# A change to a kernel

A Trainium2 kernel in raw Bass. Each change is traced through the code before it is run; then its result is given, and at the end why.

## The inputs

From the reference program:

~~~python
D_MODEL = 1024
BATCH = 1
SEQ = 512
DEPTH = 1
DEC_BATCH = 8
DEC_SEQ = 4
PAST_LEN = 256
PAGE_SIZE = 128
HEAD_DIM = 64
NSA_HEADS = D_MODEL // 128
NSA_KV_HEADS = 2
DSA_HEADS = D_MODEL // 128
DSA_KV_HEADS = 2
N_NSA_KV = 6
CMP_BLOCK = 32
CMP_STRIDE = 16
CMP_HIDDEN = 2 * HEAD_DIM
SEL_BLOCK = 64
N_SEL = 16
WINDOW = 512
IDX_HEADS = 4
IDX_DIM = 64
DSA_TOPK_MAX = 256
ROPE_THETA = 10000.0
Q_BLOCK = 128
EPS = 1e-6
NEG = -1e30
FORCED_SCORE = 1e4
IN_WIDTHS = (
    NSA_HEADS * HEAD_DIM,
    N_NSA_KV * NSA_KV_HEADS * HEAD_DIM,
    NSA_HEADS * 3,
    NSA_HEADS * HEAD_DIM,
    DSA_HEADS * HEAD_DIM,
    2 * DSA_KV_HEADS * HEAD_DIM,
    IDX_HEADS * IDX_DIM,
    IDX_DIM,
    IDX_HEADS,
    DSA_HEADS * HEAD_DIM,
    2 * D_MODEL,
)
IN_TOTAL = sum(IN_WIDTHS)
kernel_name = 'nsa_dsa_gated_hybrid_step'
_drawn_inputs = setup_inputs
def setup_inputs(seed: int = 0) -> dict:
    key = jax.random.key(seed)
    ks = jax.random.split(key, 20)
    f32 = jnp.float32
    n_pages = PAST_LEN // PAGE_SIZE
    n_used = DEC_BATCH * n_pages
    n_pool = n_used + (n_used + 3) // 4
    wb = min(WINDOW, PAST_LEN)
    width = NSA_HEADS * HEAD_DIM
    def nrm(k, shape, s=1.0):
        return jax.random.normal(k, shape, f32) * s
    page_table = jax.random.permutation(ks[0], n_pool)[:n_used].reshape(DEC_BATCH, n_pages).astype(jnp.int32)
    return {
        'x_prompt': nrm(ks[1], (BATCH, SEQ, D_MODEL)),
        'x_sample': nrm(ks[2], (DEC_BATCH, DEC_SEQ, D_MODEL)),
        'cache_nsa_kv': nrm(ks[3], (DEPTH, n_pool, PAGE_SIZE, 4, NSA_KV_HEADS, HEAD_DIM)),
        'cache_dsa_kv': nrm(ks[4], (DEPTH, n_pool, PAGE_SIZE, 2, DSA_KV_HEADS, HEAD_DIM)),
        'cache_dsa_idx_k': nrm(ks[5], (DEPTH, n_pool, PAGE_SIZE, IDX_DIM)),
        'state_nsa_win_kv': nrm(ks[6], (DEPTH, DEC_BATCH, wb, 2, NSA_KV_HEADS, HEAD_DIM)),
        'page_table': page_table,
        'c_prompt': nrm(ks[7], (BATCH, D_MODEL)),
        'c_sample': nrm(ks[8], (DEC_BATCH, D_MODEL)),
        'norm_g': 1.0 + nrm(ks[9], (DEPTH, D_MODEL), 0.02),
        'w_ada': nrm(ks[10], (DEPTH, D_MODEL, 3 * D_MODEL), 0.5 * D_MODEL ** -0.5),
        'b_ada': nrm(ks[11], (DEPTH, 3 * D_MODEL), 0.01),
        'w_in': nrm(ks[12], (DEPTH, D_MODEL, IN_TOTAL), D_MODEL ** -0.5),
        'cmp_pe': nrm(ks[13], (DEPTH, 2, CMP_BLOCK, HEAD_DIM), 0.1),
        'cmp_w1': nrm(ks[14], (DEPTH, 2, CMP_BLOCK * HEAD_DIM, CMP_HIDDEN), (CMP_BLOCK * HEAD_DIM) ** -0.5),
        'cmp_w2': nrm(ks[15], (DEPTH, 2, CMP_HIDDEN, HEAD_DIM), CMP_HIDDEN ** -0.5),
        'w_up_nsa': nrm(ks[16], (DEPTH, width, D_MODEL), width ** -0.5),
        'w_up_dsa': nrm(ks[17], (DEPTH, DSA_HEADS * HEAD_DIM, D_MODEL), (DSA_HEADS * HEAD_DIM) ** -0.5),
        'w_out': nrm(ks[18], (DEPTH, D_MODEL, D_MODEL), D_MODEL ** -0.5),
        'final_g': 1.0 + nrm(ks[19], (D_MODEL,), 0.02),
    }
def setup_inputs(seed=0):
    import zlib
    import numpy as np
    out = dict(_drawn_inputs(seed))
    spreads = {}
    factors = {'cache_nsa_kv': 4.409,
     'cache_dsa_kv': 2.688,
     'cache_dsa_idx_k': 3.016,
     'norm_g': 2.921,
     'b_ada': 4.218,
     'cmp_pe': 8.0,
     'cmp_w1': 3.86,
     'cmp_w2': 3.099,
     'final_g': 2.84}
    for name, (base, spread) in spreads.items():
        noise = np.random.default_rng([zlib.crc32(name.encode()), seed]).standard_normal(out[name].shape)
        drawn = base * np.exp(spread * noise) if base else spread * noise
        out[name] = jnp.asarray(drawn.astype(out[name].dtype))
    for name, factor in factors.items():
        out[name] = (out[name] * factor).astype(out[name].dtype)
    return out
~~~

## The kernel

This version passes the check below. Parts that the changes do not touch are left out, as marked.

~~~python
import math
from contextlib import ExitStack
import concourse.bass as bass
from concourse import mybir
F32 = mybir.dt.float32
F32R = mybir.dt.float32r
I32 = mybir.dt.int32
ALU = mybir.AluOpType
ACT = mybir.ActivationFunctionType
AX = mybir.AxisListType
P = 128
D = 1024
KT = D // P
SEQ = 512
NSEQ, NEW = 8, 4
NS = NSEQ * NEW
TOK = SEQ + NS
# ... lines 18 to 20 left out
NT = 5
HD = 64
# ... lines 23 to 41 left out
STG = [0, 1, 0, 1, 2, 0]
# ... lines 43 to 45 left out
PLAIN, ROT, DSAQ = range(3)
# ... lines 47 to 64 left out
    for kind, n, e in (("mod", (4, 0), "a"), ("qi", 0, "a"), ("modT", (4, 0), "v"), ("qi", 1, "v"), ("ki", 0, "a"),
                       ("si", 0, "v")):
        add(1, kind, n, e)
    for kind, n, e in (("cmpT", 0, "v"), ("cmpT", 1, "a"), ("k", SLC, "a"), ("kn", SLC, "v"), ("ikT", 0, "a"),
                       ("ikT", 1, "v")):
# ... lines 70 to 82 left out
    for kind, n, e in (("qs", ROT, "v"), ("hid", 0, "a"), ("mod", (4, 1), "a"), ("ck", 0, "v"), ("modT", (4, 1), "v")):
# ... lines 84 to 88 left out
    for kind, n, e in (("qs", DSAQ, "v"), ("hid", 1, "a"), ("mod", (5, 0), "a"), ("cvp", 0, "v"), ("cvs", 0, "a"),
                       ("modT", (5, 0), "v")):
        add(4, kind, n, e)
    for kind, n, e in (("mod", (5, 1), "a"), ("selx", 0, "a"), ("selx", 1, "a"), ("modT", (5, 1), "v"),
                       ("grow", 0, "v"), ("grow", 1, "v"), ("k", WIN, "a"), ("kn", WIN, "v")):
# ... lines 94 to 130 left out
LAST_OF = {owner(u): i for i, u in enumerate(UNITS) if REAL[i]}
FIRST_OF = {w: min(i for i, u in enumerate(UNITS) if REAL[i] and owner(u) == w) for w in LAST_OF}
SAMPLE_OWNERS = [w for w in range(len(OWNERS)) if OWNERS[w][0] in "ND"]
# ... lines 134 to 147 stand in the diff
        LOADS.extend([("w", job, 0), *extra, ("w", job, 1)])
    LOADS.append(("w", 6, 0))
    LOADS.extend(("kv", b, T) for b, T in KV_ORDER)
    LOADS.append(("w", 6, 1))
    for job in range(7, len(JOBS)):
        weights(job)
_plan_loads()
TILES = (4, 0, 1, 2, 3)
# ... lines 156 to 168 stand in the diff
        return 2 + LOADS[i][2]
# ... lines 170 to 176 stand in the diff
        return 0 if LOADS[i][2] else THIRD_SLOT
    return i % SLOTS
def before_in_slot(i):
    return max((k for k in range(i) if slot(k) == slot(i)), default=None)
LOAD_AT = {key: i for i, key in enumerate(LOADS)}
# ... lines 182 to 188 left out
TAB = {}
def _table_columns():
    at = 0
# ... lines 192 to 197 left out
NTAB = _table_columns()
TAB_A = TAB["mrow"][0]
def tables():
# ... lines 201 to 219 left out
    s4, g, j, tt = p // 32, p % 32 // 16, p % 16 // 4, p % 4
    ks, kt = np.arange(NS) // NEW, np.arange(NS) % NEW
# ... lines 222 to 244 left out
def spread(ap, at, n):
    dims = [list(d) for d in ap.ap]
    return bass.AP(ap.tensor, ap.offset, dims[:at] + [[0, n]] + dims[at:])
def build(nc, a, o):
    ctx = ExitStack()
    with ctx:
        def sb(name, shape, dt=F32, st=ctx):
            return st.enter_context(nc.sbuf_tensor(name, shape, dt))
        def sem(name):
            return ctx.enter_context(nc.semaphore(name))
        tab = sb("tab", [P, NTAB])
        def tb(name, rows=P):
            return tab[0:rows, TAB[name][0]:TAB[name][1]]
        ident = tb("ident")
        hT = [sb(f"hT_{n}", [P, KT, TOK], F32R) for n in ("hi", "lo")]
        stage = [sb(f"stage{i}", [P, 2048]) for i in range(SLOTS)]
        whl = [[sb(f"w_{n}{i}", [P, 2, 512], F32R) for i in range(2)] for n in ("hi", "lo")]
        cT = sb("cT", [P, KT, 32])
        gateT = sb("gateT", [P, KT, 9])
        mS = sb("b_ada_merged_samples", [P, KT, 2 * NS])
        bada = mS[0:24, 0:2, :].rearrange("p k n -> p (k n)")
        mS = mS[:, :, 0:NS]
        gates = sb("gates", [P, NT, 24])
# ... lines 268 to 274 stand in the diff
        top8 = sb("top8", [P, 8])
        abc = ExitStack()
# ... lines 277 to 299 left out
        w2 = sb("cmp_w2", [P, 2, HD], F32, ab)
# ... lines 301 to 304 left out
        AB = sb("mod_AB", [P, 2, KT, 9], F32, ab)
        hS = sb("h_samples", [P, KT, NS], F32, ab)
# ... lines 307 to 320 left out
        oz = [sb(f"oz_{n}", [P, 8, TOK], F32R, oz_only) for n in ("hi", "lo")]
# ... lines 322 to 330 left out
        mT = [sb(f"mT_{n}", [P, KT, TOK], F32R, d) for n in ("hi", "lo")]
# ... lines 332 to 335 left out
        sumsT = [sb(f"h_sums_{n}", [P, 3, 4, 272], F32R, seven_only) for n in ("hi", "lo")]
# ... lines 337 to 341 left out
        xs = stg[:, :, :].rearrange("p a n -> p (a n)")[:, 0:NT * D].rearrange("p (t n) -> p t n", t=NT)
        mod = stg[:, 2, 0:2048]
# ... lines 344 to 352 left out
        iqz = qT[DSAQ][:, 0, :]
        iqa = qT[DSAQ][0:HD, 2, 0:P]
        gateS = sg2[:, :, :].rearrange("p a n -> p (a n)")[:, 0:2 * P]
        gate_p = zs[:, :, :].rearrange("p a n -> p (a n)")[:, 0:D].rearrange("p (k n) -> p k n", k=KT)
        mod_part = relu_d[:, 0, :]
        psum = ctx.enter_context(nc.psum_tensor("psum", [P, 8, 512], F32))
        bank = [psum[:, i, :] for i in range(8)]
        in_tab, in_tab2, in_c, in_small, in_w2, in_cached = sem("in_tab"), sem("in_tab2"), sem("in_c"), sem("in_small"), sem("in_w2"), sem("in_cached")
# ... lines 361 to 367 stand in the diff
        act_step, dve_step, pool_step = sem("act_step"), sem("dve_step"), sem("pool_step")
        zeroed = sem("zeroed")
        csilu, c_turned, cT_made = sem("csilu"), sem("c_turned"), sem("cT_made")
        small_made = sem("small_made")
# ... lines 372 to 378 stand in the diff
        aux_done, aux_act, aux_dve = sem("aux_done"), sem("aux_act"), sem("aux_dve")
        score_added = sem("score_added")
        sdots_weighted, sel_made = sem("sdots_weighted"), sem("sel_made")
        stored = {n: sem(f"stored_{n}") for n in ("idx", "kv", "dkv", "win", "old", "y")}
        s_done, masked, exped = sem("scores_done"), sem("masked"), sem("exped")
        r_made, scaled = sem("r_made"), sem("scaled")
        pt_done, pt_copied = sem("pt_done"), sem("pt_copied")
        pv_done, o_copied = sem("pv_done"), sem("o_copied")
        oS_laid, oS_turned = sem("oS_laid"), sem("oS_turned")
# ... lines 388 to 398 left out
        def arrived(eng, key):
            i = LOAD_AT[key]
            eng.wait_ge(loaded[slot(i)], 16 * sum(dmas_of(LOADS[k]) for k in range(i + 1) if slot(k) == slot(i)))
        def staged(key):
            if key[:2] == ("w", LAST):
                return w_last[:, key[2], :]
            return ring[slot(LOAD_AT[key])]
# ... lines 406 to 434 left out
        for kind, _ in G_JOBS:
            tiles = NT if kind == "y" else 4
# ... lines 437 to 469 left out
        def piece(n):
            job = max(j for j in range(len(JOBS)) if FIRST[j] <= n)
            q = n - FIRST[job]
            w = T_JOBS[JOBS[job][1]][1] if JOBS[job][0] == "T" else 512
            if job in BY_SEVEN:
                return ("w", job, OPERANDS[q][0]), OPERANDS[q][1], w
            return ("w", job, q // 2), q % 2, w
# ... lines 477 to 500 left out
        def split_views(n, which):
            key, half, w = piece(n)
            kind = JOBS[key[1]][0]
            dst, hi = w_part(which, n, w), w_part(0, n, w)
            if key[1] in BY_SEVEN:
                return [(dst, weights(*key[1:], half), hi)]
            if kind == "T" or kind == "y":
                return [(dst, staged(key)[:, 2 * w * half:2 * w * half + 2 * w], hi)]
            m = {"z": 64, "un": 256, "ud": 256}.get(kind, P)
            src = staged(key)[:, :].rearrange("p (k n) -> p k n", n=2 * m)[:, :, half * m:half * m + m]
            return [(dst.rearrange("p (k n) -> p k n", n=m), src, hi.rearrange("p (k n) -> p k n", n=m))]
        def blocks_of(job):
            return 2 if JOBS[job][0] in ("un", "ud") else 1
        def h_part(x, k):
            return x[:, k, 0:SEQ] if k < KT else x[:, :, SEQ:TOK]
        def h_flat(i, k):
            return (rope_b, relu_d)[i // 2 % 2][:, i % 2, :] if k < KT else hS[:, :, :]
# ... lines 518 to 574 left out
        block = ctx.enter_context(nc.Block())
        @block.sync
        def _(sp):
            sp.dma_start(c_raw[0:1, :], a["c_prompt"]).then_inc(in_c, 16)
            sp.dma_start(c_raw[1:9, :], a["c_sample"]).then_inc(in_c, 16)
            sp.dma_start(tab[:, 0:TAB_A], a["tables"][:, 0:TAB_A]).then_inc(in_tab, 16)
            sp.dma_start(ng8, a["norm_g"].rearrange("l (k p) -> (l k) p", p=P)).then_inc(in_small, 16)
            sp.dma_start(pe32, a["cmp_pe"][0].rearrange("s (i r) d -> (s i) (r d)", r=2)).then_inc(in_small, 16)
            sp.dma_start(bada, a["b_ada"].rearrange("l (r p) -> (l r) p", p=P)).then_inc(in_small, 16)
            sp.dma_start(pages[:, :], a["page_table"].rearrange("s n -> (s n)").rearrange("(a n) -> a n", a=1)).then_inc(in_pages, 16)
            page_of = {}
            def page(i):
                return sp.value_load(pages[0:1, i:i + 1], min_val=0, max_val=a["cache_nsa_kv"].shape[1] - 1)
# ... lines 588 to 594 stand in the diff
                    pg = bass.ds(page(n), 1)
                    if step == 0:
                        at = 4 * (n // 4) + 2 * (n % 2) + n // 2 % 2
                        sp.dma_start(cached[:, HD * at:HD * at + HD],
# ... lines 599 to 605 left out
            for i, key in enumerate(LOADS):
# ... lines 607 to 614 left out
                elif former is not None:
                    old = LOADS[former]
                    if old[0] == "w":
                        sp.wait_ge(lo_made, FIRST[old[1]] + pieces_of_load(*old[1:]))
                        if old[1] in SAMPLED:
                            sp.wait_ge(q_done, 2 * SAMPLED.index(old[1]) + old[2] + 1)
                    elif old[0] == "kv":
                        sp.wait_ge(pv_done, ORD[UNITS.index(("S", *old[1:]))] + 1)
                    elif old[0] == "cmpw":
# ... lines 624 to 633 stand in the diff
                    if job in ("un", "ud"):
                        w = a["w_up_nsa" if job == "un" else "w_up_dsa"][0]
                        for g in range(2):
                            sp.dma_start(st[64 * g:64 * g + 64, :].rearrange("p (j n) -> p j n", j=4),
                                         w[256 * g:256 * g + 256, 512 * c:512 * c + 512]
                                         .rearrange("(j d) n -> d j n", j=4)).then_inc(loaded[s], 16)
# ... lines 640 to 648 left out
                    if job == "z":
                        v = st[:, :].rearrange("p (k g n) -> p k g n", k=KT, g=2)
                        for g in range(2):
                            lo = at + 256 * g + P * e
                            sp.dma_start(v[:, :, g, :], w[:, lo:lo + P].rearrange("(k p) n -> p k n", p=P))\
                                .then_inc(loaded[s], 16)
                    elif job in ("mn", "md"):
                        sp.dma_start(st[:, :].rearrange("p (k n) -> p k n", k=KT),
                                     w[:, at + 256 * e:at + 256 * e + 256].rearrange("(k p) n -> p k n", p=P))\
                            .then_inc(loaded[s], 16)
                    else:
# ... lines 660 to 665 stand in the diff
                                 .rearrange("(k p) n -> p k n", p=P)).then_inc(loaded[s], 16)
                elif kind == "cmpw":
                    sp.dma_start(st[:, :].rearrange("p (i n) -> p i n", i=16),
                                 a["cmp_w1"][0][x].rearrange("(i p) n -> p i n", p=P)).then_inc(loaded[s], 16)
                else:
                    v = st[:, :].rearrange("p (n c) -> p n c", n=8)
                    if x == WIN:
                        sp.dma_start(v, a["state_nsa_win_kv"][0, 4 * e:4 * e + 4]
                                     .rearrange("s (h p) x g d -> p (s h) (x g d)", p=PAGE)).then_inc(loaded[s], 16)
# ... lines 675 to 679 left out
            for t in TILES:
                dst = o["y_s"].rearrange("s t n -> (s t) n") if t == 4 else o["y_p"][0, P * t:P * t + P]
# ... lines 682 to 690 left out
        def _(pool):
# ... lines 692 to 695 left out
            pool.memset(rT[:, :, R_PE[1]:R_ALL], 0.0).then_inc(zeroed, 1)
# ... lines 697 to 701 left out
                    .then_inc(stored[name], 16)
                pool.dma_start(sample, stg[0:NS, buf, 4 * 512 + m[0]:4 * 512 + m[1]]).then_inc(stored[name], 16)
# ... lines 704 to 720 stand in the diff
                                   a["state_nsa_win_kv"][0, :, NEW:PAST].rearrange("s w x g d -> s (w x g d)"))\
                        .then_inc(stored["old"], 16)
                for n in before_evac(job):
                    if n < POOL_SPLITS:
                        split_lo(n)
                c0, H = ROPED[job]
                for t in TILES:
                    r = rows(t)
                    n = NT * job + place(t)
                    dst = stg[0:r, STG[job], 512 * t + c0:512 * t + c0 + HD * H]
                    rb = rope_b[0:r, n % 2, 0:HD * H]
                    if t == 4 and job in BY_QUARTERS:
                        dst, rb = stg_quarters(STG[job]), rope_b[:, n % 2, 0:P]
# ... lines 734 to 785 left out
        def _(pe):
            mm = pe.matmul
# ... lines 788 to 793 left out
            for k in range(KT):
                last = pe.transpose(bank[5][:, 9 * k:9 * k + 9], rb_all[0:9, P * k:P * k + P], ident[0:9, 0:9])
            last.then_inc(c_turned, 1)
            pe.wait_ge(in_small, 48)
# ... lines 798 to 872 stand in the diff
                    left = mS
                    pe.wait_ge(mT_lo, 4 * e + 4)
# ... lines 875 to 952 left out
            def by_seven(job):
# ... lines 954 to 956 left out
                def product(q, out, moving, first, last):
                    left = [w_part(x, n + q, 512).rearrange("p (k n) -> p k n", k=4) for x in range(2)]
                    for k in range(4):
# ... lines 960 to 963 left out
                        for tile in range(2):
                            for x, m in ((0, 0), (1, 0), (0, 1)):
                                done = mm(out[:, tile, :], left[x][:, k, P * tile:P * tile + P], moving[m][:, k, :],
                                          start=(first and k + x + m == 0), stop=(last and k == 3 and m == 1),
                                          skip_group_check=True)
# ... lines 969 to 991 left out
            def feature_major(job):
# ... lines 993 to 995 left out
                tiles = KT // each
                for n in range(FIRST[job] + (job == G0), FIRST[job + 1]):
# ... lines 998 to 1001 left out
                    for x in range(each):
# ... lines 1003 to 1015 left out
                        for k in range(tiles):
                            mov = [y[:, k + (4 if kind == "ud" else 0), :] for y in (oz if each == 2 else hT)]
                            for w, m in ((0, 0), (1, 0), (0, 1)):
                                for h in range(2):
                                    last = mm(out[:, h, :], left[w][:, k, P * x:P * x + P], halves(mov[m])[:, h, :],
                                              start=(k == 0 and w + m == 0), stop=(k == tiles - 1 and m == 1),
                                              skip_group_check=True)
# ... lines 1023 to 1031 left out
            def aux(slot):
                for i, (at, kind, n, _) in enumerate(AUX):
                    if at != slot:
                        continue
                    out = bank[5 + i % 3]
                    if i >= 3:
# ... lines 1038 to 1044 stand in the diff
                            last = mm(out[:, 16 * k:16 * k + 9], mod_part[:, P * k:P * k + P], tb("gsel"),
                                      start=True, stop=True)
                    elif kind == "qi":
# ... lines 1048 to 1137 left out
                    elif kind == "selx":
                        pe.wait_ge(sel_made, 1)
                        last = mm(out[:, 0:NKS], tb("expand", NS)[:, P * n:P * n + P], scoreS[:, :], start=True,
                                  stop=True)
                    elif kind == "grow":
                        pe.wait_ge(t_act, act_tiles(J_WIN, 3))
# ... lines 1144 to 1157 stand in the diff
            def banks_free(u):
                read = 0
# ... lines 1160 to 1170 left out
            def scores(u):
# ... lines 1172 to 1184 left out
                elif kind == "P":
                    parts = pieces_of(unit)
                    for k, (br, t, c0) in enumerate(parts):
                        left = qT[ROT if br < DSA else DSAQ][:, unit[2], P * t:P * t + P]
                        n = P * (t + 1)
                        for g in range(2):
                            half = slice(64 * g, 64 * g + 64)
# ... lines 1192 to 1329 left out
        def _(act):
            A = act.activation
            told = {}
            latest = []
            def tell(s):
                told[id(s)] = told.get(id(s), 0) + 1
                latest[:] = [s, told[id(s)]]
                return s, 1
            def own():
                if latest:
                    act.wait_ge(*latest)
            def link(ins):
                ins.then_inc(*tell(act_step))
                own()
# ... lines 1344 to 1348 left out
            for t in range(NT):
# ... lines 1350 to 1352 left out
                A(rTs[0:rows(t), 0:4, :], xs[0:rows(t), t, :].rearrange("p (a n) -> p a n", a=4), ACT.Square,
                  accum_out=norm[0:rows(t), t:t + 1])\
                    .then_inc(*tell(squared))
            act.wait_ge(ms_made, 2)
# ... lines 1357 to 1368 stand in the diff
                    act.wait_ge(sum_made, 4 * BY_SEVEN.index(job) + OPERANDS[n - FIRST[job]][2])
                if n - FIRST[job] < 2:
                    act.wait_ge(piece_used, n - 1)
                else:
                    act.wait_ge(half_used, by_seven_before(n - 1))
                A(half_of(dst, 0), half_of(src, 0), ACT.Copy).then_inc(*tell(hi_half))
                own()
                act.wait_ge(piece_used, n - 1)
                A(half_of(dst, 1), half_of(src, 1), ACT.Copy).then_inc(*tell(hi_made))
            def split_hi(n):
                own()
                arrived(act, piece(n)[0])
                job = piece(n)[0][1]
                if job in BY_SEVEN:
                    halves_hi(job, n)
                    return
                if n >= FIRST[LAST]:
                    act.wait_ge(piece_used, FIRST[LAST - 1])
                elif n >= 2:
                    act.wait_ge(piece_used, n - 1)
# ... lines 1389 to 1416 stand in the diff
                    for h in range(4):
                        last = A(iwr[NS * h:NS * h + NS, :], bank[4][NS * h:NS * h + NS, P + h:P + h + 1], ACT.Copy)
                elif job == J_KV:
                    for q in (0, 1, 3):
                        A(st[:, P * q:P * q + P], quarter[q], ACT.Copy)
# ... lines 1422 to 1430 left out
            def read_tiles(job):
                if not ACT_READS[job]:
                    return
                if job == J_KV:
# ... lines 1435 to 1441 stand in the diff
                    act.wait_ge(aux_done, aux_last_read(J_NQ))
                for t in TILES:
# ... lines 1444 to 1447 left out
                    st = stg[0:r, STG[job], 512 * t:512 * t + 512]
# ... lines 1449 to 1616 left out
            for job in range(G0, len(JOBS)):
# ... lines 1618 to 1653 left out
                if kind == "y":
                    for n in before_evac(job):
                        split_hi(n)
                    for i, t in enumerate(TILES):
# ... lines 1658 to 1662 left out
                        if c:
                            own()
                            act.wait_ge(y_ms, i + 1)
                            A(norm[0:r, 18 + t:19 + t], norm[0:r, 2 * t + 1:2 * t + 2], ACT.Sqrt, scale=1.0 / D,
                              bias=norm[0:r, 12 + t:13 + t]).then_inc(*tell(y_root))
# ... lines 1668 to 1674 left out
        def _(dve):
            told = {}
            latest = []
            def tell(s):
                told[id(s)] = told.get(id(s), 0) + 1
                latest[:] = [s, told[id(s)]]
                return s, 1
            def own():
                if latest:
                    dve.wait_ge(*latest)
            def link(ins):
                ins.then_inc(*tell(dve_step))
                own()
            tt, ts, stt, cp = dve.tensor_tensor, dve.tensor_scalar, dve.scalar_tensor_tensor, dve.tensor_copy
            dve.wait_ge(c_turned, 1)
# ... lines 1690 to 1702 stand in the diff
            dve.wait_ge(rooted, 1)
            link(dve.reciprocal(norm[:, 24:28], norm[:, 16:20]))
            link(dve.reciprocal(norm[0:NS, 28:29], norm[0:NS, 20:21]))
            for t in range(NT):
# ... lines 1707 to 1767 stand in the diff
                if piece(n)[0][1] in BY_SEVEN:
                    (dst, src, hi), = split_views(n, 1)
                    arrived(dve, piece(n)[0])
                    dve.wait_ge(hi_half, by_seven_before(n + 1))
                    tt(half_of(dst, 0), half_of(src, 0), half_of(hi, 0).bitcast(F32), ALU.subtract)\
                        .then_inc(*tell(lo_half))
                    own()
                    dve.wait_ge(hi_made, n + 1)
                    tt(half_of(dst, 1), half_of(src, 1), half_of(hi, 1).bitcast(F32), ALU.subtract)\
                        .then_inc(*tell(lo_made))
                    return
                dve.wait_ge(hi_made, n + 1)
                arrived(dve, piece(n)[0])
                for dst, src, hi in split_views(n, 1):
                    last = tt(dst, src, hi.bitcast(F32), ALU.subtract)
                last.then_inc(*tell(lo_made))
# ... lines 1784 to 1826 left out
            def aux(slot):
                for i, (at, kind, n, e) in enumerate(AUX):
# ... lines 1829 to 1844 left out
                    if kind == "sdots":
                        aux_wait(dve, "sdots", 0)
                        dve.wait_ge(t_act, act_tiles(J_IDX, 3))
                        ts(relu_s[:, :], relu_s[:, :], iwr[:, 0:1], None, ALU.mult).then_inc(*tell(sdots_weighted))
# ... lines 1849 to 1851 left out
                    if kind == "modT":
                        dve.wait_ge(aux_done, i + 1)
                        own()
                        c, e = n
# ... lines 1856 to 1862 stand in the diff
                        continue
                    if kind == "ck":
# ... lines 1865 to 1875 left out
                    elif kind == "si":
# ... lines 1877 to 1880 left out
                        for r in range(2):
                            half = iqz[HD * r:HD * r + HD, NEW * r:P]
                            dst = bass.AP(half.tensor, half.offset,
# ... lines 1884 to 2230 left out
~~~

## The check

Each version is built for the chip and then run in the instruction-level simulator with its race detector on. The run must end, and the outputs must be finite and agree with the reference within bounds. A version can fail by a data race, a semaphore race, a deadlock, NaN or inf, wrong values, a read of memory that it has not written, or a refusal by the build. The simulator fills memory that was never written with NaN and refuses most reads of bytes that still belong to an earlier tile.

## Change 1, to the kernel above

~~~diff
--- before.py
+++ after.py
@@ -134,14 +134,16 @@
 KV_ORDER = [(u[1], u[2]) for u in UNITS if u[0] == "K"]
 def kv_slot(b, T):
     return KV_ORDER.index((b, T)) % 2
+MODS = [(0, 0), (2, 0), (0, 1), (2, 1), (1, 0), (3, 0), (1, 1), (3, 1)]
 LOADS = []
 def _plan_loads():
     def weights(job):
         LOADS.extend(("w", job, e) for e in range(loads_of(job)))
-    for c, e in ((0, 0), (2, 0), (1, 1), (3, 1)):
-        LOADS.extend(("ada", c, h) for h in range(2))
-        if c >= 2:
-            LOADS.append(("w", 0, e))
+    LOADS.append(("w", 0, 0))
+    for i, (c, e) in enumerate(MODS):
+        LOADS.append(("ada", c, e))
+        if i == 4:
+            LOADS.append(("w", 0, 1))
     for job, extra in ((1, [("ada", 4, 0)]), (2, []),
                        (3, [("cmpw", 0, 0), ("ada", 4, 1)]),
                        (4, [("cmpw", 1, 0), ("ada", 5, 0)]), (5, [("ada", 5, 1)])):
@@ -156,13 +158,11 @@
 SAMPLED = [i for i, x in enumerate(JOBS) if x[0] in "Ty"]
 SAMPLES_AT = {SAMPLED[-2]: (1, 3)}
 SLOTS = 2
-CHUNKS = (0, 2, 1, 3)
 FIRST_SLOTS, N_FIRST = 4, 10
 THIRD_SLOT = 8
-MOD_BANK = {0: 5, 2: 6, 1: 4, 3: 5}
-X_BANK = (0, 1, 2, 3, 6, 4, 5, 7)
-ADA_SLOT = {0: (0, 1), 2: (2, 3), 1: (6, 7), 3: (0, 1)}
-H_ORDER = [0, 1, 2, 3, 4, 5, KT, 6, 7]
+X_BANK = (0, 1, 5, 6, 5, 6, 5, 6)
+ADA_SLOT = dict(zip(MODS, (0, 1, 2, 3, 0, 1, 6, 7)))
+H_ORDER = [0, 1, 2, 3, 4, 5, 6, KT, 7]
 CACHED_BEFORE = [("w", 1, 1), ("w", 3, 0), ("cmpw", 1, 0)]
 def slot(i):
     if LOADS[i][:2] == ("w", len(JOBS) - 1):
@@ -170,7 +170,7 @@
     if LOADS[i][:2] == ("w", 0):
         return FIRST_SLOTS + LOADS[i][2]
     if i < N_FIRST:
-        return ADA_SLOT[LOADS[i][1]][LOADS[i][2]]
+        return ADA_SLOT[LOADS[i][1:]]
     if LOADS[i][0] == "w" and LOADS[i][1] >= BY_SEVEN[0]:
         if JOBS[LOADS[i][1]][0] in ("un", "ud"):
             return 1
@@ -268,7 +268,7 @@
         grow = sb("gate_rows", [P, 2, 3])
         gtmp = sb("gate_tmp", [P, 24])
         gT = sb("norm_gT", [P, KT])
-        bT = sb("b_adaT", [P, 3, KT])
+        bT = sb("b_adaT", [P, KT])
         norm = sb("norm_stats", [P, 32])
         stats = sb("softmax_stats", [P, 4, 16])
         pages = sb("page_row", [1, NSEQ * NPAGE], I32)
@@ -361,7 +361,6 @@
         in_x = [sem(f"in_x{t}") for t in range(NT)]
         in_pages = sem("in_pages")
         loaded = [sem(f"loaded{i}") for i in range(THIRD_SLOT + 1)]
-        pe_freed = sem("pe_freed")
         hi_made, lo_made = sem("hi_made"), sem("lo_made")
         piece_used = sem("piece_used")
         hi_half, lo_half, half_used = sem("hi_half"), sem("lo_half"), sem("half_used")
@@ -372,7 +371,6 @@
         mod_done, mod_copied = sem("mod_done"), sem("mod_copied")
         ab_done, ab_made = sem("ab_done"), sem("ab_made")
         squared, ms_made, rooted, xn_made = sem("squared"), sem("ms_made"), sem("rooted"), sem("xn_made")
-        x_copied = [sem(f"x_copied_{n}") for n in ("act", "dve")]
         x_turned, xs_turned, h_made, h_hi, h_lo = sem("x_turned"), sem("xs_turned"), sem("h_made"), sem("h_hi"), sem("h_lo")
         t_done, t_dve, t_act, q_done = sem("t_done"), sem("t_dve"), sem("t_act"), sem("q_done")
         roped = sem("roped")
@@ -588,7 +586,7 @@
             def cached_rows(step):
                 if step == 0:
                     sp.wait_ge(in_pages, 16)
-                    sp.wait_ge(mod_done, CHUNKS.index(1) + 1)
+                    sp.wait_ge(mod_done, MODS.index((1, 1)) + 1)
                 else:
                     sp.wait_ge(aux_done, AUX_AT[("ikT", 1) if step == 1 else ("raw", (0, 3))] + 1)
                 for n in range(16):
@@ -624,10 +622,8 @@
                         sp.wait_ge(aux_done, AUX_AT[("hid", old[1])] + 1)
                     elif old[1] >= 4:
                         sp.wait_ge(aux_done, AUX_AT[("mod", old[1:])] + 1)
-                    elif old[2]:
-                        sp.wait_ge(mod_done, CHUNKS.index(old[1]) + 1)
                     else:
-                        sp.wait_ge(pe_freed, CHUNKS.index(old[1]) + 1)
+                        sp.wait_ge(mod_done, MODS.index(old[1:]) + 1)
                 st = staged(key)
                 if kind == "w":
                     job, c = JOBS[x]
@@ -660,6 +656,11 @@
                         sp.dma_start(st[:, 0:4 * n].rearrange("p (k n) -> p k n", k=4),
                                      w[512 * e:512 * e + 512, at:at + n].rearrange("(k p) n -> p k n", p=P))\
                             .then_inc(loaded[s], 16)
+                elif kind == "ada" and x < 4:
+                    at = 512 * x + 256 * e
+                    sp.dma_start(st[:, :].rearrange("p (k n) -> p k n", k=KT),
+                                 a["w_ada"][0][:, at:at + 256].rearrange("(k p) n -> p k n", p=P))\
+                        .then_inc(loaded[s], 16)
                 elif kind == "ada":
                     sp.dma_start(st[:, :].rearrange("p (k n) -> p k n", k=4),
                                  a["w_ada"][0][512 * e:512 * e + 512, 512 * x:512 * x + 512]
@@ -704,17 +705,14 @@
             def split_lo(n):
                 pool.wait_ge(hi_made, n + 1)
                 arrived(pool, piece(n)[0])
-                if n >= 2:
-                    pool.wait_ge(piece_used, n - 1)
+                pool.wait_ge(piece_used, n - 1)
                 for dst, src, hi in split_views(n, 1):
                     last = pool.tensor_tensor(dst, src, hi.bitcast(F32), ALU.subtract)
                 last.then_inc(lo_made, 1)
-            split_lo(0)
-            split_lo(1)
-            pool.wait_ge(mod_done, CHUNKS.index(1) + 1)
-            pool.memset(iqz, 0.0).then_inc(zeroed, 1)
             split_lo(2)
             split_lo(3)
+            pool.wait_ge(mod_done, MODS.index((3, 1)) + 1)
+            pool.memset(iqz, 0.0).then_inc(zeroed, 1)
             for job in range(6):
                 if job == 1:
                     pool.dma_start(o["win_s"][0, :, 0:PAST - NEW].rearrange("s w x g d -> s (w x g d)"),
@@ -798,75 +796,103 @@
             pe.transpose(bank[6][:, 0:8], ng8, ident[0:8, 0:8])
             pe.transpose(bank[6][:, 8:40], pe32, ident[0:32, 0:32])
             pe.transpose(bank[6][:, 40:64], bada, ident[0:24, 0:24]).then_inc(c_turned, 1)
-            def modulation(c, e, out, alone):
+            def bias():
+                mm(bank[7][:, 0:256], bada, spread(ident[0:24, 0:2 * KT], 2, 16), start=True, stop=False,
+                   skip_group_check=True)
+            def block(i):
+                c, e = MODS[i]
+                arrived(pe, ("ada", c, e))
+                if i:
+                    pe.wait_ge(mod_copied, i)
+                w = staged(("ada", c, e))[:, :].rearrange("p (k n) -> p k n", k=KT)
+                at = 256 * (c // 2)
+                for k in range(KT):
+                    r = 32 * (k % 4)
+                    last = mm(bank[4][r:r + 32, at:at + 256], cT[:, k, :], w[:, k, :], start=(k < 4), stop=(k >= 4),
+                              skip_group_check=True)
+                last.then_inc(mod_done, 1)
+            def modulation(c, e, out):
                 arrived(pe, ("ada", c, e))
                 w = staged(("ada", c, e))[:, :].rearrange("p (k n) -> p k n", k=4)
                 for k in range(4):
                     last = mm(out[32 * k:32 * k + 32, :], cT[:, 4 * e + k, :], w[:, k, :],
-                              start=(alone or e == 0), stop=(alone or e == 1), skip_group_check=True)
+                              start=True, stop=True, skip_group_check=True)
                 return last
             def turn_x(k):
+                if k >= 4:
+                    pe.wait_ge(h_hi, k - 1)
+                    pe.wait_ge(h_made, k - 1)
                 for t in range(4):
                     last = pe.transpose(bank[X_BANK[k]][:, P * t:P * t + P], xs[:, t, P * k:P * k + P], ident)
                 last.then_inc(x_turned, 1)
-            def turn_first_half(t):
+            def turn_first(t):
                 pe.wait_ge(xn_made, t + 1)
-                for k in range(4):
-                    last = pe.transpose(bank[k][:, P * t:P * t + P], xs[:, t, P * k:P * k + P], ident)
+                for k in range(2):
+                    last = pe.transpose(bank[X_BANK[k]][:, P * t:P * t + P], xs[:, t, P * k:P * k + P], ident)
                     if t == 3:
                         last.then_inc(x_turned, 1)
             pe.wait_ge(cT_made, 1)
             pe.wait_ge(small_made, 1)
-            def turn_mod(w, half):
-                pe.wait_ge(mod_copied, 2 * half + w + 1)
-                if half and not w:
-                    pe.wait_ge(ab_made, 1)
-                for k in range(4 * half, 4 * half + 4):
-                    last = mm(bank[7][:, 16 * (w * KT + k):16 * (w * KT + k) + 9],
-                              mod[:, D * w + P * k:D * w + P * k + P], tb("gsel"), start=True, stop=True)
-                if w:
-                    last.then_inc(ab_done, 1)
-            def first_job(k):
+            def turn_mod(j):
+                if j:
+                    pe.wait_ge(ab_made, j)
+                pe.wait_ge(mod_copied, 2 * j + 2)
+                for w in range(2):
+                    for k in (2 * j, 2 * j + 1):
+                        last = mm(bank[7][:, 16 * (w * KT + k):16 * (w * KT + k) + 9],
+                                  mod[:, D * w + P * k:D * w + P * k + P], tb("gsel"), start=False, stop=True,
+                                  skip_group_check=True)
+                last.then_inc(ab_done, 1)
+            def first_job(k, tiles):
                 n, i = k // 2, k % 2
                 _, _, w = piece(n)
-                if not i:
-                    pe.wait_ge(lo_made, n + 1)
+                pe.wait_ge(lo_made, n + 1)
                 pe.wait_ge(h_lo, H_ORDER.index(k) + 1)
-                for t in range(4):
-                    if not k and t < 2:
-                        pe.wait_ge(x_copied[t], 1)
+                for t in tiles:
+                    if not k and t == 1:
+                        pe.wait_ge(h_made, 2)
+                        pe.wait_ge(h_hi, 2)
                     last = three(bank[t][:, 0:w], [x[:, k, P * t:P * t + P] for x in hT],
                                  [w_part(x, n, w)[:, i * w:i * w + w] for x in range(2)], k == 0, k == KT - 1)
                     if k == KT - 1 and t < 3:
                         last.then_inc(t_done, 1)
-                if i:
+                if i and 3 in tiles:
                     last.then_inc(piece_used, 1)
-            modulation(0, 0, bank[5], False).then_inc(pe_freed, 1)
-            modulation(0, 1, bank[5], False).then_inc(mod_done, 1)
+            block(0)
+            block(1)
             for t in range(4):
-                turn_first_half(t)
-            modulation(2, 0, bank[6], False).then_inc(pe_freed, 1)
-            turn_mod(0, 0)
-            modulation(2, 1, bank[6], False).then_inc(mod_done, 1)
+                turn_first(t)
             pe.wait_ge(xn_made, NT)
             for k in range(KT):
                 last = pe.transpose(bank[7][:, 256 + NS * k:256 + NS * k + NS], xs[0:NS, 4, P * k:P * k + P],
                                     ident[0:NS, 0:NS])
             last.then_inc(xs_turned, 1)
-            turn_mod(1, 0)
+            bias()
+            turn_mod(0)
+            turn_x(2)
+            turn_x(3)
+            block(2)
+            first_job(0, (0, 2, 3, 1))
+            block(3)
+            first_job(1, (0, 1))
+            turn_mod(1)
+            first_job(1, (2, 3))
+            block(4)
             turn_x(4)
-            modulation(1, 0, bank[4], False).then_inc(pe_freed, 1)
-            first_job(0)
-            modulation(1, 1, bank[4], False).then_inc(mod_done, 1)
-            first_job(1)
-            modulation(3, 0, bank[5], False).then_inc(pe_freed, 1)
-            turn_mod(0, 1)
             turn_x(5)
-            modulation(3, 1, bank[5], False).then_inc(mod_done, 1)
-            first_job(2)
-            turn_mod(1, 1)
+            first_job(2, range(4))
+            block(5)
+            first_job(3, (0, 1))
+            turn_mod(2)
+            first_job(3, (2, 3))
+            block(6)
             turn_x(6)
-            first_job(3)
+            first_job(4, range(4))
+            block(7)
+            turn_x(7)
+            first_job(5, (0, 1))
+            turn_mod(3)
+            first_job(5, (2, 3))
             def samples(job, e):
                 left = hS
                 if JOBS[job] == ("y", 0):
@@ -1038,7 +1064,7 @@
                         e = AUX[i - 3][3]
                         pe.wait_ge(aux_act if e == "a" else aux_dve, sum(x[3] == e for x in AUX[:i - 2]))
                     if kind == "mod":
-                        last = modulation(*n, out, True)
+                        last = modulation(*n, out)
                     elif kind == "modT":
                         aux_wait(pe, "mod", n)
                         for k in range(4):
@@ -1144,14 +1170,11 @@
                         last = mm(out[:, 0:24], tb("expand", NS)[:, P * n:P * n + P], gates[0:NS, 4, :], start=True,
                                   stop=True)
                     last.then_inc(aux_done, 1)
-            first_job(4)
+            first_job(6, range(4))
             pe.wait_ge(h_made, H_ORDER.index(KT) + 1)
-            turn_x(7)
-            first_job(5)
             samples(0, 0)
             samples(0, 1)
-            first_job(6)
-            first_job(7)
+            first_job(7, range(4))
             pe.wait_ge(in_tab2, 16)
             for job in range(1, G0):
                 token_major(job, hT)
@@ -1357,12 +1380,11 @@
             A(norm[:, 16:20], norm[:, 8:12], ACT.Sqrt)
             A(norm[0:NS, 20:21], norm[0:NS, 12:13], ACT.Sqrt).then_inc(*tell(rooted))
             def copy_mod(i):
-                c = CHUNKS[i]
+                c, e = MODS[i]
                 act.wait_ge(mod_done, i + 1)
-                if i == 3:
-                    act.dma_start(tab[:, TAB_A:NTAB], a["tables"][:, TAB_A:NTAB]).then_inc(in_tab2, 16)
-                    act.dma_start(w2[:, :, :], a["cmp_w2"][0].rearrange("s p d -> p s d")).then_inc(in_w2, 16)
-                A(mod[:, 512 * c:512 * c + 512], bank[MOD_BANK[c]][:, :], ACT.Copy).then_inc(*tell(mod_copied))
+                at = 512 * c + 256 * e
+                A(mod[:, at:at + 256], bank[4][:, 256 * (c // 2):256 * (c // 2) + 256], ACT.Copy)\
+                    .then_inc(*tell(mod_copied))
             def halves_hi(job, n):
                 (dst, src, _), = split_views(n, 0)
                 if OPERANDS[n - FIRST[job]][2]:
@@ -1389,28 +1411,34 @@
                 for dst, src, _ in split_views(n, 0):
                     last = A(dst, src, ACT.Copy)
                 last.then_inc(*tell(hi_made))
-            def h_high(i):
-                k = H_ORDER[i]
-                act.wait_ge(h_made, i + 1)
-                own()
-                A(h_part(hT[0], k), h_flat(i, k), ACT.Copy).then_inc(*tell(h_hi))
+            def h_high(k):
+                act.wait_ge(ab_made, k // 2 + 1)
+                act.wait_ge(x_turned, k + 1)
+                A(h_part(hT[0], k), bank[X_BANK[k]][:, :], ACT.Identity, scale=AB[:, 1, k, 0:1], bias=AB[:, 0, k, 0:1])\
+                    .then_inc(*tell(h_hi))
+            told[id(hi_made)] = 2
             copy_mod(0)
             copy_mod(1)
-            act.wait_ge(x_turned, 2)
-            A(h_flat(0, 0), bank[X_BANK[0]][:, :], ACT.Copy)
-            A(h_flat(1, 1), bank[X_BANK[1]][:, :], ACT.Copy).then_inc(*tell(x_copied[0]))
-            split_hi(0)
-            split_hi(1)
-            for i in range(4):
-                h_high(i)
+            h_high(0)
+            h_high(1)
             copy_mod(2)
             copy_mod(3)
+            h_high(2)
+            h_high(3)
             split_hi(2)
+            copy_mod(4)
+            copy_mod(5)
             h_high(4)
             h_high(5)
             split_hi(3)
-            for i in range(6, KT + 1):
-                h_high(i)
+            copy_mod(6)
+            copy_mod(7)
+            act.dma_start(tab[:, TAB_A:NTAB], a["tables"][:, TAB_A:NTAB]).then_inc(in_tab2, 16)
+            act.dma_start(w2[:, :, :], a["cmp_w2"][0].rearrange("s p d -> p s d")).then_inc(in_w2, 16)
+            h_high(6)
+            act.wait_ge(h_made, H_ORDER.index(KT) + 1)
+            A(h_part(hT[0], KT), h_flat(0, KT), ACT.Copy).then_inc(*tell(h_hi))
+            h_high(7)
             def read_samples(job, st):
                 quarter = [bank[4][NS * q:NS * q + NS, 0:P] for q in range(4)]
                 if job == J_IDX:
@@ -1435,7 +1463,7 @@
                     act.wait_ge(x_turned, KT)
                     act.wait_ge(xs_turned, 1)
                 if job == J_NQ:
-                    act.wait_ge(ab_done, 2)
+                    act.wait_ge(ab_done, 4)
                 if job == J_DKV:
                     act.wait_ge(aux_done, aux_last_read(J_NQ))
                 if job == J_WIN:
@@ -1690,13 +1718,17 @@
             dve.wait_ge(zeroed, 1)
             cp(cT[:, :, 0:9], bank[5][:, 0:72].rearrange("p (k n) -> p k n", k=KT)).then_inc(*tell(cT_made))
             dve.wait_ge(c_turned, 2)
-            link(cp(gT[:, :], bank[6][:, 0:8]))
-            cp(bT[:, 0, :], bank[6][:, 40:48])
-            stt(out=bT[:, 1, :], in0=bank[6][:, 48:56], scalar=1.0, in1=gT[:, :], op0=ALU.add, op1=ALU.mult)
-            cp(bT[:, 2, :], bank[6][:, 56:64])
+            cp(gT[:, :], bank[6][:, 0:8])
+            cp(bT[:, :], bank[6][:, 56:64])
             cp(rT[:, :, R_PE[0]:R_PE[0] + 2], bank[6][:, 8:24].rearrange("p (m i) -> p i m", i=8))
             cp(rT[:, :, R_PE[1]:R_PE[1] + 2], bank[6][:, 24:40].rearrange("p (m i) -> p i m", i=8))\
                 .then_inc(*tell(small_made))
+            for n in range(2):
+                (dst, src, hi), = split_views(n, 1)
+                arrived(dve, piece(n)[0])
+                cp(hi, src).then_inc(*tell(hi_made))
+                own()
+                tt(dst, src, hi.bitcast(F32), ALU.subtract).then_inc(*tell(lo_made))
             dve.wait_ge(squared, NT)
             ts(norm[:, 8:12], norm[:, 0:4], 1.0 / D, EPS, ALU.mult, ALU.add).then_inc(*tell(ms_made))
             ts(norm[0:NS, 12:13], norm[0:NS, 4:5], 1.0 / D, EPS, ALU.mult, ALU.add).then_inc(*tell(ms_made))
@@ -1707,61 +1739,40 @@
                 r = rows(t)
                 ts(xs[0:r, t, :], xs[0:r, t, :], norm[0:r, 24 + t:25 + t], None, ALU.mult).then_inc(*tell(xn_made))
             dve.wait_ge(small_made, 1)
-            dve.wait_ge(x_turned, 4)
-            cp(h_flat(2, 2), bank[X_BANK[2]][:, :])
-            cp(h_flat(3, 3), bank[X_BANK[3]][:, :]).then_inc(*tell(x_copied[1]))
-            def make_ab(half):
-                dve.wait_ge(ab_done, half + 1)
-                mod_ps = bank[7][:, 0:256].rearrange("p (w k n) -> p w k n", w=2, k=KT)[:, :, 4 * half:4 * half + 4, 0:9]
-                ks = slice(4 * half, 4 * half + 4)
-                tt(AB[:, 1, ks], mod_ps[:, 1], spread(gT[:, ks], 2, 9), ALU.mult).then_inc(*tell(dve_step))
-                tt(AB[:, 0, ks], mod_ps[:, 0], spread(bT[:, 0, ks], 2, 9), ALU.add)
+            def make_ab(j):
+                dve.wait_ge(ab_done, j + 1)
+                ks = slice(2 * j, 2 * j + 2)
+                mod_ps = bank[7][:, 0:256].rearrange("p (w k n) -> p w k n", w=2, k=KT)[:, :, ks, 0:9]
+                cp(AB[:, 0, ks], mod_ps[:, 0])
+                stt(out=AB[:, 1, ks], in0=mod_ps[:, 1], scalar=1.0, in1=spread(gT[:, ks], 2, 9), op0=ALU.add,
+                    op1=ALU.mult).then_inc(*tell(ab_made))
                 own()
-                tt(AB[:, 1, ks], AB[:, 1, ks], spread(bT[:, 1, ks], 2, 9), ALU.add).then_inc(*tell(ab_made))
-                dve.wait_ge(ab_made, half + 1)
-            def lo_of_h(i):
+            def lo_of_h(k):
                 own()
+                i = H_ORDER.index(k)
                 dve.wait_ge(h_hi, i + 1)
-                k = H_ORDER[i]
                 tt(h_part(hT[1], k), h_flat(i, k), h_part(hT[0], k).bitcast(F32), ALU.subtract).then_inc(*tell(h_lo))
-            def make_h(i):
-                k = H_ORDER[i]
-                if k == KT:
-                    dve.wait_ge(xs_turned, 1)
-                    own()
-                    tmp = h_flat(i, k).rearrange("p k (s t) -> p k s t", s=NSEQ)
-                    link(tt(tmp, bank[7][:, 256:256 + KT * NS].rearrange("p (k s t) -> p k s t", k=KT, s=NSEQ),
-                            spread(AB[:, 1, :, 1:9], 3, NEW), ALU.mult))
-                    tt(tmp, tmp, spread(AB[:, 0, :, 1:9], 3, NEW), ALU.add).then_inc(*tell(h_made))
-                else:
-                    if k < 2:
-                        dve.wait_ge(x_copied[0], 1)
-                    elif k >= 4:
-                        dve.wait_ge(x_turned, k + 1)
-                    own()
-                    x = h_flat(i, k) if k < 4 else bank[X_BANK[k]][:, :]
-                    ts(h_flat(i, k), x, AB[:, 1, k, 0:1], AB[:, 0, k, 0:1], ALU.mult, ALU.add)\
-                        .then_inc(*tell(h_made))
-            make_ab(0)
-            make_h(0)
-            make_h(1)
-            lo_of_h(0)
-            make_h(2)
-            make_h(3)
-            lo_of_h(1)
-            lo_of_h(2)
-            lo_of_h(3)
-            make_ab(1)
-            make_h(4)
-            make_h(5)
-            lo_of_h(4)
-            lo_of_h(5)
-            make_h(6)
-            make_h(7)
-            lo_of_h(6)
-            make_h(8)
-            lo_of_h(7)
-            lo_of_h(8)
+            def make_h(k):
+                dve.wait_ge(x_turned, k + 1)
+                own()
+                ts(h_flat(H_ORDER.index(k), k), bank[X_BANK[k]][:, :], AB[:, 1, k, 0:1], AB[:, 0, k, 0:1], ALU.mult,
+                   ALU.add).then_inc(*tell(h_made))
+            def make_h_samples():
+                dve.wait_ge(xs_turned, 1)
+                own()
+                tmp = hS[:, :, :].rearrange("p k (s t) -> p k s t", s=NSEQ)
+                link(tt(tmp, bank[7][:, 256:256 + KT * NS].rearrange("p (k s t) -> p k s t", k=KT, s=NSEQ),
+                        spread(AB[:, 1, :, 1:9], 3, NEW), ALU.mult))
+                tt(tmp, tmp, spread(AB[:, 0, :, 1:9], 3, NEW), ALU.add).then_inc(*tell(h_made))
+            for j in range(4):
+                make_ab(j)
+                make_h(2 * j)
+                lo_of_h(2 * j)
+                if j == 3:
+                    make_h_samples()
+                    lo_of_h(KT)
+                make_h(2 * j + 1)
+                lo_of_h(2 * j + 1)
             dve.wait_ge(in_tab2, 16)
             def split_lo(n):
                 own()
@@ -1856,7 +1867,7 @@
                         dst = gateT[:, 4 * (c - 4):4 * (c - 4) + 4, :]
                         part_t = src[:, 0:64].rearrange("p (k n) -> p k n", k=4)[:, :, 0:9]
                         if e == 0:
-                            b = spread(bT[:, 2, 4 * (c - 4):4 * (c - 4) + 4], 2, 9)
+                            b = spread(bT[:, 4 * (c - 4):4 * (c - 4) + 4], 2, 9)
                             tt(dst, part_t, b, ALU.add).then_inc(*tell(aux_dve))
                         else:
                             tt(dst, dst, part_t, ALU.add).then_inc(*tell(aux_dve))
~~~

### Trace

1. The hunks in order.
   - Plan: `MODS` holds eight 256-wide blocks; `LOADS` becomes w(0,0), five ada blocks, w(0,1), three ada blocks.
   - Constants: new `X_BANK`, `ADA_SLOT`, `H_ORDER`; `slot()` reads `LOADS[i][1:]`.
   - `bT` shrinks to `[P, KT]`; `pe_freed` and `x_copied` go.
   - SP: `cached_rows(0)` waits on block (1,1), ada slots are reused on `mod_done`, and a 256-column ada DMA is added.
   - Pool: `split_lo(0)` and `(1)` go, and the `iqz` memset moves.
   - PE: `bias`, `block`, `turn_x`, `turn_first`, `turn_mod`, `first_job` and their order (banks 0, 1, 4 to 7).
   - ACT: `copy_mod` per block, `h_high` straight from PSUM, `hi_made` counted from 2.
   - DVE: splits pieces 0 and 1, `make_ab` four times, `make_h` from PSUM, `bT` index.

2. Load slots. Indices 0 to 9 go to slots 4,0,1,2,3,0,5,1,6,7, ten entries, which agrees with `N_FIRST`. Index 5, ada(1,0), follows ada(0,0) in slot 0 and waits `mod_done` 1. Index 7, ada(3,0), waits 2. Index 10 takes slot 0 and waits 5. Each DMA writes 8 × 256 = 2048 columns, and `block` reads `w[:, k, :]` of that view. `iqz` waits 8, which covers slots 6 and 7. `cached_rows` waits 7, before block (3,1) in slot 7 is read; what `cached` overlays is left out.

3. Do the blocks in bank 4 lose sums? For k=0..3 each quadrant gets start=True, and k=4..7 add to quadrants 0..3. The next block waits `mod_copied` ≥ i, so its clear and its writes come after the ACT copy. Copy targets: (0,1) goes to columns 256..511, (3,1) to 1792..2047. `turn_mod(1)` reads columns 256.. and 1280.. after `mod_copied` 4, which are blocks (0,1) and (2,1). The order holds for all four j.

4. Bank 7. The sample transposes fill 256..511, then `bias` starts the bank and writes 0..255. The Trainium skill's PSUM page says a start clears bits, not data, so the transposes survive. Column 16r+n gets `bada[r, p]`, r = 0..15, shift rows then scale rows. `turn_mod` adds with start=False where the bits are set. `make_ab` then forms shift, and (1+scale)·g, equal to the old algebra. `bada` is complete by the wait `in_small` 48, and its overlay `mS` is used only by late jobs. `turn_mod(j)` waits `ab_made` j, so DVE has left bank 7. Closed.

5. Can the hi/lo counts be met by other increments? DVE adds `hi_made` 1, 2 and `lo_made` 1, 2 before anything that makes `h_lo` 1. ACT's third `hi_made` needs `piece_used` 1, which follows `first_job(1)`, which follows `h_lo` 1. Pool's third `lo_made` needs `hi_made` 3. ACT starts its own count with `told[id(hi_made)] = 2`. DVE's count of `lo_made` for the later splits depends on lines left out.

6. Does PE stall? `first_job(0)` needs `h_lo` 1, which needs `turn_mod(0)`, `h_high(0)` and `make_h(0)`; all are issued earlier. `block(3)` needs `mod_copied` 3, after `h_high(1)`. `turn_x(4)` needs `h_hi` 3 and `h_made` 3, which need `ab_made` 2 from `turn_mod(1)`, earlier. `block(5)` needs `copy_mod(4)`, behind `split_hi(2)`, which needs `piece_used` 1, already given by `first_job(1, (2, 3))`. `block(7)` needs `copy_mod(6)`, behind `split_hi(3)` and `piece_used` 2, given by `first_job(3, (2, 3))`. At the end DVE's `lo_of_h(KT)` needs `h_hi` 8, and ACT issues that after `h_made` 8. No cycle.

7. Order lists. `H_ORDER` is 0..6, KT, 7. DVE makes 0..6, the samples, 7; ACT does 6, KT, 7. The counts agree. `h_flat` for index 4 is rope_b half 0, last read by `lo_of_h(0)`, on the same engine with `own()` between.

8. Reuse of x banks by PE. k=2,4,6 share bank 5 and k=3,5,7 share bank 6. `turn_x(6)` waits `h_hi` 5 and `h_made` 5, so both readers of k=4 are done. `first_job(0, (0, 2, 3, 1))` writes bank 0 after `h_lo` 1 and bank 1 after `h_made` 2 and `h_hi` 2. PE against each reader is ordered.

9. Are the two readers ordered against each other? ACT has `act.wait_ge(ab_made, k // 2 + 1)`, `act.wait_ge(x_turned, k + 1)`, then `A(h_part(hT[0], k), bank[X_BANK[k]][:, :], ACT.Identity, ...)`. DVE has `dve.wait_ge(x_turned, k + 1)`, `own()`, then `ts(h_flat(...), bank[X_BANK[k]][:, :], ...)`. For k=0, ACT is released by `ab_made` 1 and `x_turned` 1. DVE's `own()` waits for the same `ab_made` 1. Both then read all 512 columns and 128 partitions of bank 0. `h_hi` is awaited by DVE only in `lo_of_h`, after its read, and `h_made` is not awaited by ACT for these k.

10. Is a read beside a read harmless? The Trainium skill's PSUM page says ScalarE and VectorE reading one bank in the same quadrant at once raise PSUM_COLLISION, and colliding reads mostly return wrong data. In the removed lines ACT copied banks 0 and 1, DVE copied 2 and 3, ACT's `h_high` read SBUF, and DVE alone read the later banks. The separation went with `x_copied` and with the `h_made` wait in `h_high`. For k=2 both wait for `ab_made` 2 and bank 5; for k=6, `ab_made` 4 and bank 5 again. The pair recurs, and no printed line orders it.

11. Operand check on the rest. `stt` has one PSUM input and an SBUF `spread(gT)`. ACT's scale and bias are `[P, 1]` slices of `AB`, complete at `ab_made`. `bias` has a 16 × 16 moving view against 256 output columns, equal counts. `bT` now holds only the gate rows 56..63, which `modT` reads.

12. Ranking. Sums, counts, slots and the wait graph close on the printed lines. The unordered ACT and DVE reads of one PSUM bank in step 9 start on the same semaphore, so they overlap on almost any schedule, and they come first. What remains uncertain is whether the detector counts read beside read as the bank conflict. The forecast is a bank conflict, reported as a data race.

Verdict before the run: it fails with a data race (chance of passing: 45 in 100).

### Result

The version failed with a data race.

~~~text
PsumBankConflict: PSUM bank conflict (core 0): DVE READ(psum) and the earlier Activation READ(psum) both use PSUM bank 0, partitions 0-31, and nothing orders them: the earlier instruction is Activation instruction #16 and engine DVE is only synchronized with Activation instructions through #15.
Prior Instruction I-6063 : ACT Activation wait:S[x_turned]>=1 out=[dt.float32r@hT_hi_set:[[4352, 128], [1, 512]]] in=[dt.float32@psum_set:[[4096, 128], [1, 512]], dt.float32@mod_AB_set:[[144, 128], [1, 1]], dt.float32@mod_AB_set+72:[[144, 128], [1, 1]], 0] func=ActivationFunctionType.Identity  update:S[h_hi]++1
Current Instruction I-7349 : DVE TensorScalarPtr wait:S[ab_made]>=1 out=[dt.float32@rope_b_set:[[1024, 128], [1, 512]]] in=[dt.float32@psum_set:[[4096, 128], [1, 512]], dt.float32@mod_AB_set+72:[[144, 128], [1, 1]], dt.float32@mod_AB_set:[[144, 128], [1, 1]]] op0=AluOpType.mult reverse0=False op1=AluOpType.add reverse1=False apply_transpose=False is_tensor_scalar_addr=False is_scalar_tensor_tensor=False is_tensor_tensor_scan=False negate_second_output=False  update:S[h_made]++1
~~~

## Trying a fix

Step 9 found this: for k=0 the Activation Identity waits for x_turned 1 and the DVE TensorScalarPtr for ab_made 1, and both read bank 0. All eight k share the slip, so one h_made wait inside h_high orders every pair.

~~~diff
--- before.py
+++ after.py
@@ -1415,4 +1415,5 @@
                 act.wait_ge(ab_made, k // 2 + 1)
                 act.wait_ge(x_turned, k + 1)
+                act.wait_ge(h_made, H_ORDER.index(k) + 1)
                 A(h_part(hT[0], k), bank[X_BANK[k]][:, :], ACT.Identity, scale=AB[:, 1, k, 0:1], bias=AB[:, 0, k, 0:1])\
                     .then_inc(*tell(h_hi))
~~~

ACT now reads each x bank only after DVE's make_h has read it. The counts are 1 to 7 for k=0..6 and 9 for k=7, with the samples at 8. DVE issues make_h(k) before the lo_of_h(k) that waits for h_hi, so no cycle appears. PE already waits for both readers. The remaining risk is a fault the conflict hid, chiefly in overlays or counts on left-out lines. Chance of passing: 80 in 100.

The patched version passed the check.

The run confirms that one wait in `h_high` orders all eight pairs of reads; the patched version was not run on a chip. It cures the fault and keeps the direct PSUM read on ACT. It gives up the overlap of the two reads, which the rule forbids. The older waits on `ab_made` and `x_turned` are now implied. `make_h(k)` waiting for `h_hi` would be another place; no run tested it.

## Why change 1 failed

The rule is the one that step 10 takes from the Trainium skill's PSUM page: two engines on one bank and quadrant collide, reads beside reads included. A chip would be harmed when they overlap, which is likely here: the page gives an error status and mostly wrong data for the readers. Before the change each bank of transposed x had one reader, and ACT's `h_high` read SBUF after `h_made`.

The trace in hindsight. The forecast of the trace was right, and steps 9 and 10 decided it. One label in step 11 slips: 56..63 are columns of bank 6 and hold rows 16..23 of `bada`, which are the gate rows. Step 1's list of PE banks leaves out 2 and 3, which `first_job` writes for tiles 2 and 3; nothing in the forecast turned on it. Step 2 (what `cached` overlays) and step 5 (later `lo_made` counts on DVE) rested on left-out lines. The failing run settles step 12's doubt: the detector does count a read beside a read. The patched version leaves the bank 7 bias, the block order, the load slots and the counts from 2 as they were, so its pass supports steps 2 to 5 in the simulator, and step 6 with one more wait on ACT.

To carry over. When a change makes a second engine read a PSUM bank directly instead of an SBUF copy, check that a semaphore orders the two readers, since ScalarE and VectorE reads of one bank and quadrant at the same time collide too.
